# A change to a kernel

A Trainium2 kernel in raw Bass. Each change is traced through the code before it is run; then its result is given, and at the end why.

## The inputs

From the reference program:

~~~python
D_MODEL = 1024
BATCH = 1
SEQ = 512
DEPTH = 2
GRID_W = 64
CTX_LEN = 256
HEAD_DIM = 64
MIX_HALF = D_MODEL // 2
N_MOD = 9
D_FF = ((8 * D_MODEL // 3 + 127) // 128) * 128
EPS = 1e-6
ROPE_THETA = 10000.0
NEG = -1e30
N_EVEN = (DEPTH + 1) // 2
N_ODD = DEPTH // 2
A_HEADS = MIX_HALF // HEAD_DIM
A_KV_HEADS = A_HEADS // 4
WINDOW = 128
A_BLOCK = 128
A_W = A_HEADS * HEAD_DIM
A_KV = A_KV_HEADS * HEAD_DIM
B_GROUPS = MIX_HALF // HEAD_DIM
B_CHUNK = 128
B_W = B_GROUPS * HEAD_DIM
EVEN_SPLIT = [A_W, A_W + A_KV, A_W + 2 * A_KV, A_W + 2 * A_KV + B_W]
EVEN_IN = A_W + 2 * A_KV + 2 * B_W
EVEN_MIX = A_W + B_W
POOL_WINDOWS = (2, 4, 8, 16)
C_GROUPS = len(POOL_WINDOWS)
C_W = MIX_HALF
C_GROUP_W = C_W // C_GROUPS
D_HEADS = MIX_HALF // HEAD_DIM
D_W = D_HEADS * HEAD_DIM
NA_ROWS = 8
NA_COLS = 16
ODD_SPLIT = [C_W, C_W + D_W, C_W + 2 * D_W]
ODD_IN = C_W + 3 * D_W
ODD_MIX = C_W + D_W
DEPTH_2 = 1
HEAD_DIM_2 = 128
DN_HEADS = D_MODEL // 256
CONV_WIDTH = 4
CHUNK = 64
def setup_inputs(seed=0):
    out = dict(first_inputs(seed))
    for name, value in second_inputs(seed + 1).items():
        if name != "x":
            out[name + "_2"] = value
    return out
def setup_inputs(seed=0):
    import zlib
    import numpy as np
    out = dict(_drawn_inputs(seed))
    spreads = {}
    factors = {'ctx': 2.836,
     'a_q_gain': 8.0,
     'a_k_gain': 8.0,
     'a_sink': 8.0,
     'b_v_gain': 7.67,
     'b_bias': 3.44,
     'c_scale': 2.851,
     'd_q_gain': 8.0,
     'd_k_gain': 8.0,
     'd_rpb': 8.0,
     'norm_w_2': 5.685,
     'dn_dt_bias_2': 8.0,
     'dn_norm_w_2': 8.0,
     'q_norm_w_2': 8.0,
     'k_norm_w_2': 8.0}
    for name, (base, spread) in spreads.items():
        noise = np.random.default_rng([zlib.crc32(name.encode()), seed]).standard_normal(out[name].shape)
        drawn = base * np.exp(spread * noise) if base else spread * noise
        out[name] = jnp.asarray(drawn.astype(out[name].dtype))
    for name, factor in factors.items():
        out[name] = (out[name] * factor).astype(out[name].dtype)
    return out
~~~

## The kernel

This version passes the check below. Parts that the changes do not touch are left out, as marked.

~~~python
import concourse.bass as bass
from concourse import mybir
import math
import numpy as np
from contextlib import ExitStack
P = 128
D = 1024
KD = D // P
TX, TC = 512, 256
T = TX + TC
TZ = T + 2
ZROW = T + 64
SHIFT = T
# ... lines 14 to 26 left out
HF = TX - P
# ... lines 28 to 61 left out
        self.steps, self.s, self.banks, self.waits = UNITS, None, None, None
        self.first = k == 0 and stage.name.endswith("up0")
# ... lines 64 to 79 left out
    second = [Stage("dn_in", 12, KD, "x"), Stage("dn_z", 4, KD, "x"), Stage("gates_dn", 8, KD, "x")]
# ... lines 81 to 111 left out
    assert sum(len(x) for x in mods.values()) == NMODS
    return tiles, ada, mods
def build(nc, t):
# ... lines 115 to 117 left out
    ST = {s.name: s for s in STAGES}
# ... lines 119 to 121 left out
    with ctx:
# ... lines 123 to 127 left out
        def sb(name, at, shape, dt=f32):
# ... lines 129 to 138 left out
        R_AT = region(R_SIZE)
        SCR_AT = region(words(4, T))
# ... lines 141 to 166 left out
        cols = small("cols", [64])
# ... lines 168 to 176 left out
        psum = ctx.enter_context(nc.psum_tensor("psum", [P, 4096], f32))
        assert place["at"] <= nc.sbuf_usable_end, place["at"]
        AQ, AK, BV, DQ, DK, CS, NW2, DNW, QN, KN, SINK, QS = 0, 1, 2, 6, 7, 8, 12, 20, 21, 24, 27, 43
# ... lines 180 to 230 left out
        ox = sb("ox", R_AT, [8, TX])
        okv = sb("okv", R_AT + words(8, TX), [8, T])
# ... lines 233 to 238 left out
        nbias = sb("nbias", o2 + words(6, 512), [2, 768])
        o3 = o2 + words(6, 512) + words(2, 768)
        od_pt = sb("od_pt", o3, [2, 512])
        PADP = TX + 16
        pa = sb("pa", o3, [3, PADP])
        wpool = sb("wpool", o3 + words(3, PADP), [4, P])
        orr = sb("orr", o3 + words(3, PADP) + words(4, P), [80])
        assert o3 + words(3, PADP) + words(4, P) + words(80) <= R_AT + words(23, T)
        assert 2 * 512 <= 3 * PADP
        od_s = sb("od_s", SCR_AT, [3, 512])
# ... lines 249 to 298 left out
        def S(name):
            if name not in made:
                made[name] = ctx.enter_context(nc.semaphore(name))
            return made[name]
        raw_loaded = [S(f"raw_loaded{c}") if c % 2 == 0 else S(f"ada_loaded{c}") for c in range(2 * NRAW)]
        w_hi, w_lo, tile_done, drained = S("w_hi"), S("w_lo"), S("tile_done"), S("drained")
# ... lines 305 to 313 left out
        DR, SILU, last_in, slot, banks = {}, {}, {}, 1, {}
        DUOS = []
        READS, COPIES = [0], [0]
# ... lines 317 to 430 left out
        for at in [(PROD[0].n, 0), (PROD[1].n, 0)]:
# ... lines 432 to 460 left out
        assert [j for n in ORDER for j in MODS_AHEAD[n]] == list(range(NMODS))
        def all_drained(stage):
            return DR[stage.n[-1]]
# ... lines 464 to 662 left out
        SQ_ALL = 2
        NSUM, ADA_ACC, MOD_AT = 3072, 3072, 3072
        NPS = {k: 0 if k in (2, 3) else 2048 for k in range(7)}
# ... lines 666 to 732 left out
        def operand_lo(dve, k, c, scale, shifts=None):
# ... lines 734 to 742 left out
        EVEN, ODD, GROUPS = (5, UNITS + 1), (0, 3), ((5, 7), (2, 5), (0, 2))
# ... lines 744 to 1171 left out
        def ffn_act(act, f):
# ... lines 1173 to 1175 left out
            for up, down, pairs in ffn_parts(f):
                def silu(n, j):
# ... lines 1178 to 1186 left out
                    else:
                        act.wait_ge(gate_scaled, pairs + j // 2 + 1)
                        for g, _, _, a in up.parts:
                            part = to[:, a:a + (TX, TC)[g]]
                            last = nc.scalar.activation(part, part, ACT.Silu,
                                                        bias=gshift[:, j // 2 % 2, g:g + 1])
# ... lines 1193 to 1201 left out
        def ffn_dve(dve, f):
# ... lines 1203 to 1206 left out
            for up, down, pairs in ffn_parts(f):
                def hidden(n, j):
                    jj, b = j // 2, j // 2 % 2
                    p, gate = scr[:, 2 + b, 0:tok], scr[:, b, 0:tok]
                    if f < 3:
# ... lines 1212 to 1214 left out
                        to = p if j % 2 else gate
                        ins = nc.vector.tensor_tensor(to, acc(n, 0, T), rf[:, 0:T], ALU.mult)
# ... lines 1217 to 1221 left out
                        for g, _, _, a in up.parts:
                            part = slice(a, a + (TX, TC)[g])
                            ins = nc.vector.scalar_tensor_tensor(p[:, part], p[:, part],
                                                                 acc(n, SHIFT + g, SHIFT + g + 1), gate[:, part],
                                                                 ALU.add, ALU.mult)
                    else:
# ... lines 1228 to 1231 left out
                        ins = nc.vector.tensor_tensor(p, gate, acc(n, 0, tok), ALU.mult)
# ... lines 1233 to 1303 left out
        def mod_finish(dve, layer, kind, c, both, ins):
            m = mod[:, layer, kind, c, 0:both]
            if kind % 3 == 1:
                link(dve, "dve", ins)
                ins = nc.vector.scalar_tensor_tensor(amul[:, layer, kind // 3, c, 0:both], m, 1.0,
                                                     bc(ngain[:, layer, kind // 3, c], [P, 4, both]),
                                                     ALU.add, ALU.mult)
            elif kind in (2, 8):
                link(dve, "dve", ins)
                ins = nc.vector.tensor_scalar(m, m, 0.5, None, ALU.mult)
# ... lines 1314 to 1452 left out
        def group(name, items, mean, sq, rr, early=0):
# ... lines 1454 to 1490 left out
        def head_roots(act, gr):
            act.wait_ge(hn_mm, gr.items[-1].k + 1)
            nc.scalar.activation(gr.rr[:, 0, 0:gr.total], psum[:, gr.sums:gr.sums + gr.total], ACT.Sqrt,
                                 bias=eps_c[:, 0:1], scale=gr.mean).then_inc(hn_sd, 1)
# ... lines 1495 to 1524 left out
        at_qk, at_s, at_e, at_p, at_t, at_pc, at_pv, at_o = [S("att_" + x) for x in
            ("scores", "scores_read", "exp", "probs", "transposed", "probs_t", "pv", "out")]
        O0, PT0 = 3072, 2048
        class Unit:
            def __init__(self, keys, segs, vals, out, s, pt):
                self.keys, self.segs, self.vals, self.out, self.s, self.pt = keys, segs, vals, out, s, pt
            def scores(self, c, w):
                return psum[:, 1024 + c:1024 + c + w]
            def probs(self, c, w):
                return self.s[:, self.i % 2, c:c + w]
            def sums(self):
                return psum[:, O0:O0 + P]
# ... lines 1537 to 1539 left out
        total = {"u": 0}
# ... lines 1541 to 1591 left out
        def att_dve(dve, name, fill, settle):
            us = units[name]
            def scale_scores(u):
                w, k = len(u.vals) * P, u.u % 4
                dve.wait_ge(at_qk, u.u + 1)
                if u.i > 1:
                    dve.wait_ge(at_t, u.u - 1)
                for c, cw, m, scale in u.segs:
                    ins = nc.vector.scalar_tensor_tensor(u.probs(c, cw), u.scores(c, cw), scale, m,
                                                         ALU.mult, ALU.add)
                link(dve, "dve", ins)
                link(dve, "dve", nc.vector.reduce_max(nmx[:, k:k + 1], u.probs(0, w), AX.X))
                nc.vector.tensor_scalar(nmx[:, k:k + 1], nmx[:, k:k + 1], -1.0, None, ALU.mult).then_inc(at_s, 1)
            def divide(u):
                w, k = len(u.vals) * P, u.u % 4
                dve.wait_ge(at_e, u.u + 1)
                link(dve, "dve", nc.vector.reciprocal(rinv[:, k:k + 1], rsum[:, k:k + 1]))
                nc.vector.tensor_scalar(u.probs(0, w), u.probs(0, w), rinv[:, k:k + 1], None,
                                        ALU.mult).then_inc(at_p, 1)
# ... lines 1611 to 1637 left out
        class Along:
# ... lines 1639 to 1641 left out
            def take(self, count, within=False):
                part = self.units[self.at:self.at + count]
                if within:
                    part = [u for u in part if u[:2] == part[0][:2]]
# ... lines 1646 to 1665 left out
        class EvenUnit:
# ... lines 1667 to 1692 left out
            def scores(self, c, w):
                return psum[:, self.own_s + c:self.own_s + c + w]
# ... lines 1695 to 1736 left out
        def qk_root(act, i):
            act.wait_ge(e_sum, i + 1)
            if i < 2:
                nc.scalar.activation(er[:, 6 * i:6 * i + 6], psum[:, E_SUM + 6 * i:E_SUM + 6 * i + 6], ACT.Sqrt,
                                     bias=eps_c[:, 0:1], scale=1.0 / 64).then_inc(e_root, 1)
            else:
                c = 12 * i - 12
                nc.scalar.activation(er[:, c:c + 12], psum[:, E_SUM + c:E_SUM + c + 12], ACT.Sqrt,
                                     bias=eps_c[:, 2:3], scale=1.0).then_inc(e_root, 1)
# ... lines 1746 to 1803 left out
        def beside_act(act, run, i, count):
# ... lines 1805 to 1826 left out
            if i in VV_GAIN:
                k = VV_GAIN[i]
                nc.scalar.activation(row(k), row(k), ACT.Copy, scale=cols[:, BV + k:BV + k + 1]).then_inc(v_gained, 1)
            if i == VV_ROOT:
                act.wait_ge(v_sum, 4)
                nc.scalar.activation(vr[:], psum[:, E_SUM + 64:E_SUM + 112], ACT.Sqrt,
                                     bias=eps_c[:, 0:1], scale=1.0 / 64).then_inc(e_root, 1)
# ... lines 1834 to 1891 left out
        def cat_hi(act, j):
# ... lines 1893 to 1895 left out
            else:
                act.wait_ge(at_o, 12 * (c - 4) + 12)
# ... lines 1898 to 1907 left out
        def even_pe(pe):
# ... lines 1909 to 1943 left out
            pe.wait_ge(drained, all_drained(EQ))
            pe.wait_ge(ev_mask_in, 16)
            def score(i):
                u = EUNITS[i]
                pe.wait_ge(zq_lo, i + 1)
                if i == SECOND_S:
                    pe.wait_ge(drained, all_drained(EU))
                elif i:
                    pe.wait_ge(at_e, i if i < SECOND_S else i - 1)
                for (k_hi, k_lo), c, w in u.keys:
                    masks = u.mask_pe if c == 512 else []
                    nc.tensor.matmul(u.scores(c, w), u.place, k_hi, start=True, stop=False)
                    last = nc.tensor.matmul(u.scores(c, w), u.place, k_lo, start=False, stop=not masks)
                    for at, m in masks:
                        last = nc.tensor.matmul(u.scores(at, P), ident[:], ev_mask[:, m:m + P], start=False,
                                                stop=(at, m) == masks[-1])
                last.then_inc(at_qk, 1)
            def transposes(i):
                u = EUNITS[i]
                pe.wait_ge(at_p, i + 1)
                if i >= 1:
                    pe.wait_ge(at_pc, i)
                for j in range(len(u.vals)):
                    last = nc.tensor.transpose(psum[:, E_PT + j * P:E_PT + (j + 1) * P],
                                               u.probs()[:, j * P:(j + 1) * P], ident[:])
                last.then_inc(at_t, 1)
            def values(i):
                pair = EUNITS[i:i + 2]
                pe.wait_ge(at_pc, i + 2)
                if i >= 2:
                    pe.wait_ge(at_o, i)
                tiles = len(pair[0].vals)
                for j in range(tiles):
                    for u in pair:
                        last = nc.tensor.matmul(psum[u.r, E_OUT:E_OUT + P], u.vals[j],
                                                ev_pt[:, u.u % 2, j * P:(j + 1) * P],
                                                start=j == 0, stop=j == tiles - 1)
                last.then_inc(at_pv, 2)
# ... lines 1982 to 2005 left out
        def even_act(act):
# ... lines 2007 to 2016 left out
            for turn in range(EV_TURNS):
# ... lines 2018 to 2020 left out
                if turn in (2, 3):
                    act.wait_ge(e_rope, turn)
                    nc.scalar.activation(kh[:, turn - 2, :], ev[:, KROW + turn - 2, :], ACT.Copy).then_inc(ek_hi, 1)
# ... lines 2024 to 2030 left out
            for i in range(NE + 2):
                if i < NE:
                    u = EUNITS[i]
                    act.wait_ge(at_s, i + 1)
                    nc.scalar.activation(u.probs(), u.scores(u.c0, u.w), ACT.Exp, bias=nmx[:, u.k:u.k + 1],
                                         scale=er[:, u.factor:u.factor + 1],
                                         accum_out=rsum[:, u.k:u.k + 1]).then_inc(at_e, 1)
                    nc.scalar.activation(esink[:, u.k:u.k + 1], cols[:, SINK + u.hd:SINK + u.hd + 1], ACT.Exp,
                                         bias=nmx[:, u.k:u.k + 1]).then_inc(at_sink, 1)
                if 1 <= i < NE - 3:
                    act.wait_ge(at_qk, i)
                    query_hi(i + 3)
                if 1 <= i <= NE:
                    u = EUNITS[i - 1]
                    act.wait_ge(at_t, i)
                    if i >= 3:
                        act.wait_ge(at_pv, (i - 1) // 2 * 2)
                    nc.scalar.activation(ev_pt[:, u.u % 2, 0:u.w], psum[:, E_PT:E_PT + u.w], ACT.Copy).then_inc(at_pc, 1)
                if i >= 3 and i % 2:
                    u = EUNITS[i - 3]
                    act.wait_ge(at_pv, i - 1)
                    nc.scalar.activation(u.pair_out, psum[:, E_OUT:E_OUT + P], ACT.Copy).then_inc(at_o, 2)
# ... lines 2053 to 2057 left out
        def even_dve(dve):
            def along(n, k):
                if k == 2:
                    dve.wait_ge(n_r, 2)
                    nc.vector.tensor_scalar(permqe[:], perm_a[:], cols[:, AQ:AQ + 1], None, ALU.mult).then_inc(e_perm, 1)
                    link(dve, "dve", nc.vector.tensor_scalar(nsinks[:], cols[:, SINK:SINK + 8], -1.0, None, ALU.mult))
# ... lines 2064 to 2090 left out
            def divide(i):
                u = EUNITS[i]
                r = slice(u.k, u.k + 1)
                dve.wait_ge(at_sink, i + 1)
                link(dve, "dve", nc.vector.tensor_tensor(rsum[:, r], rsum[:, r], esink[:, r], ALU.add))
                link(dve, "dve", nc.vector.reciprocal(rinv[:, r], rsum[:, r]))
                nc.vector.tensor_scalar(u.probs(), u.probs(), rinv[:, r], None, ALU.mult).then_inc(at_p, 1)
            def maximum(i):
                u = EUNITS[i]
                m = nmx[:, u.k:u.k + 1]
                dve.wait_ge(at_qk, i + 1)
                if u.masks:
                    link(dve, "dve", nc.vector.tensor_tensor(u.masks[0], u.masks[0], u.masks[1], ALU.add))
                link(dve, "dve", nc.vector.reduce_max(m, u.scores(u.c0, u.w), AX.X))
                nc.vector.tensor_scalar(m, m, er[:, 48 + u.factor:49 + u.factor], nsinks[:, u.hd:u.hd + 1],
                                        ALU.mult, ALU.min).then_inc(at_s, 1)
            dve.wait_ge(ev_mask_in, 16)
            for i in range(NE + 2):
                if SECOND_S <= i < NE:
                    maximum(i)
                if 1 <= i <= NE:
                    divide(i - 1)
                if i < SECOND_S:
                    maximum(i)
                if i - 1 in VV_STEPS:
                    vv_rows_dve(dve, VV_STEPS[i - 1])
                if i - 1 in MIX_STEPS:
                    mix_dve(dve, MIX_STEPS[i - 1])
                beside_dve(dve, run, i, chunks_at(i - 1) if i else 0)
                if i - 1 in CAT_STEPS:
                    cat_lo(dve, CAT_STEPS[i - 1])
            cat_lo(dve, 7)
            dve.wait_ge(mod_done, 12)
            form_dve(dve, 2, EO, lambda c, g: mod[:, 0, 5, c, g:g + 1])
# ... lines 2125 to 2135 stand in the diff
            return ap.rearrange("p (r c) -> p r c", c=GW)
        def columns_first(ap):
            return ap.rearrange("p (c r) -> p r c", r=GH)
# ... lines 2139 to 2196 stand in the diff
            return 2 * k + 2
        def turned(m, part):
            return 4 * m + 2 * part + 1
        def copied(m, part):
            return 4 * m + 2 * part + 2
        def kv_done(m, v):
            return DR[OKV0.n[v]] if m == 0 else DR[OKV.n[2 * m - 2 + v]]
        def odd_pool(pool):
# ... lines 2205 to 2222 stand in the diff
            if g == 3:
                pe.wait_ge(pool_cp, 1)
            nc.tensor.matmul(psum[:, POOL_AT[g]:POOL_AT[g] + TX], wpool[:, g, :], ox[:, g, :],
                             start=True, stop=True).then_inc(pool_mm, 1)
        def pool_copy(act, g):
            act.wait_ge(pool_mm, g + 1)
            nc.scalar.activation(h[:, 2 * g:2 * g + 2, TX:T], psum[:, POOL_AT[g]:POOL_AT[g] + TX]
                                 .rearrange("p (a n) -> p a n", a=2), ACT.Copy,
                                 scale=cols[:, CS + g:CS + g + 1]).then_inc(pool_cp, 1)
        def q_square(act, m):
            act.wait_ge(drained, DR[OX.n[4 + m]])
            if m >= 2:
                act.wait_ge(o_sum, m - 1)
            nc.scalar.activation(osq[:, m % 2, 0:TX], ox[:, 4 + m, :], ACT.Square).then_inc(o_sq, 1)
        def q_sum(pe, m):
            pe.wait_ge(o_sq, m + 1)
            for n in range(4):
                c = O_AUX + 8 * m + 2 * n
                last = token_sums(c, query_tile(osq[:, m % 2, 0:TX], n), sel64[:, 18:20])
            last.then_inc(o_sum, 1)
        def k_square(act, m):
            act.wait_ge(drained, kv_done(m, 0))
            act.wait_ge(o_sum, 3 + m)
            if m >= 2:
                act.wait_ge(o_spr, 2 * m - 2)
            nc.scalar.activation(osq[:, m % 2, :], okv[:, m, :], ACT.Square).then_inc(o_sq, 1)
        def k_sum(pe, m):
            pe.wait_ge(o_sq, 5 + m)
            if m:
                pe.wait_ge(o_vals, copied(m - 1, 1))
            else:
                pe.wait_ge(o_factors, roots(0))
            for a in range(6):
                c = O_AUX + 2 * a
                last = token_sums(c, osq[:, m % 2, a * P:(a + 1) * P], sel64[:, 18:20])
            last.then_inc(o_sum, 1)
        def od_factors(k):
            return orr[:, 0:32] if k == 0 else orr[:, 20 + 12 * k:32 + 12 * k]
        def od_root(act, k):
            act.wait_ge(o_sum, 4 + k)
            if k:
                act.wait_ge(o_factors, factors(k - 1))
            f = od_factors(k)
            nc.scalar.activation(f, psum[:, O_AUX:O_AUX + f.shape[-1]], ACT.Sqrt,
                                 bias=eps_c[:, 0:1], scale=1.0 / 64).then_inc(o_factors, 1)
        def od_reciprocal(dve, k):
            dve.wait_ge(o_factors, roots(k))
            nc.vector.reciprocal(od_factors(k), od_factors(k)).then_inc(o_factors, 1)
        def k_repeat(act, m):
            act.wait_ge(o_factors, factors(m + 1))
            nc.scalar.activation(osq[:, m % 2, :].rearrange("p (n d) -> p n d", n=12),
                                 od_factors(m + 1).unsqueeze(2).to_broadcast([P, 12, 64]),
                                 ACT.Copy).then_inc(o_rep, 1)
# ... lines 2276 to 2294 stand in the diff
                pe.wait_ge(o_vals, copied(m, 0))
            else:
                pe.wait_ge(drained, kv_done(m, 1))
                pe.wait_ge(o_kn, 2 * m + 2)
            first, end = SPANS[part]
            for a in range(first, end):
                c = O_AUX + (a - first) * P
                last = nc.tensor.transpose(psum[:, c:c + P], okv[:, 4 + m, a * P:(a + 1) * P], ident[:])
            last.then_inc(o_vals, 1)
        def v_copy(act, m, part):
            act.wait_ge(o_vals, turned(m, part))
            first, end = SPANS[part]
            nc.scalar.activation(ovt[:, first:end, m * P:(m + 1) * P], psum[:, O_AUX:O_AUX + (end - first) * P]
                                 .rearrange("p (a n) -> p a n", n=P), ACT.Copy).then_inc(o_vals, 1)
        def out_chunk(pe, q):
            pe.wait_ge(o_cat_lo, q + 1)
            for n in OO.n[0:2]:
                if q == 0:
                    weights_ready(pe, n)
                last = chunk_products(OO, n, q, zh, zl)
                if q == KD - 1:
                    last.then_inc(tile_done, 1)
        def cat_source(c):
            if c < 4:
                return h[:, 2 * c:2 * c + 2, TX:T], lambda ap: ap.rearrange("p (a n) -> p a n", a=2)
            return columns_first(ox[:, c, :]), rows_first
        def odd_cat_hi(act, c):
            if c == 0:
                act.wait_ge(tile_done, done(OKV.n[-1]))
            if c < 4:
                act.wait_ge(pool_cp, c + 1)
            else:
                act.wait_ge(at_o, OU0 + 8 * (c - 4) + 8)
            x, like = cat_source(c)
            nc.scalar.activation(like(zh[:, c, TC:T]), x, ACT.Copy).then_inc(o_cat_hi, 1)
# ... lines 2330 to 2333 left out
        def odd_pe(pe):
# ... lines 2335 to 2347 left out
            products(pe, OX, zh, zl, ready=operand_ready, side=beside_chunk, then=border, early=zl_early)
# ... lines 2349 to 2352 left out
                q_sum(pe, 2 + k)
            products(pe, OKV0, zh, zl, then=later)
            run = Along(OKV)
            for turn, count in enumerate(OD_BEFORE):
                if turn == 1:
                    k_sum(pe, 0)
                if turn in (2, 3):
                    odd_spread(pe, 0, turn - 2)
                if turn == 4:
                    v_turn(pe, 0, 0)
# ... lines 2363 to 2421 stand in the diff
            def along(n, k):
                if k == 0:
                    norm_logs(act, 4)
                    norm_roots(act, 4)
                if k >= 6:
                    q_square(act, k - 6)
            act_tiles(act, OX, along)
            def later(n, k):
                for g in ((0, 1), (2, 3))[k]:
# ... lines 2431 to 2433 left out
            run = Along(OKV)
            for turn, count in enumerate(OD_BEFORE):
                if turn == 0:
                    k_square(act, 0)
                    od_root(act, 0)
                if turn == 1:
                    od_root(act, 1)
                    k_repeat(act, 0)
                if turn == 4:
# ... lines 2443 to 2478 stand in the diff
        def beside_splits(eng, run, count, beside):
            for s, k, q in run.take(count):
                if q == 0:
                    beside(eng, s.n[k])
        def odd_dve(dve):
            link(dve, "dve", nc.vector.tensor_scalar(cols[:, DK:DK + 1], cols[:, DK:DK + 1], cols[:, DQ:DQ + 1], 0.125,
                                                     ALU.mult, ALU.mult))
            def drain_columns(stage, n, dst, turned=0):
                dve.wait_ge(tile_done, done(n))
                for g, s, e, a in stage.parts:
                    x, to, f = acc(n, a, a + e - s), dst[:, s:e], rf[:, TC:T] if g == 0 else rf[:, 0:TC]
                    if g:
                        ins = nc.vector.tensor_tensor(to, x, f, ALU.mult)
                        continue
                    x, to, f = rows_first(x), columns_first(to), rows_first(f)
                    for first, end in ((turned, GW), (0, turned))[:1 + (turned > 0)]:
                        at = (first - turned) % GW
                        ins = nc.vector.tensor_tensor(to[:, :, at:at + end - first], x[:, :, first:end],
                                                      f[:, :, first:end], ALU.mult)
                link(dve, "dve", ins)
                for g, s, e, a in stage.parts:
                    ins = nc.vector.tensor_scalar(dst[:, s:e], dst[:, s:e], acc(n, SHIFT + g, SHIFT + g + 1), None,
                                                  ALU.add)
                ins.then_inc(drained, 1)
            def pool_group(g):
                if g == 0:
                    dve.wait_ge(drained, DR[OX.n[3]])
# ... lines 2506 to 2509 left out
                link(dve, "dve", nc.vector.tensor_copy(pa[:, 0, 8:8 + TX], ox[:, g, :]))
# ... lines 2511 to 2519 left out
                nc.vector.tensor_tensor(ox[:, g, :], mean, ox[:, g, :], ALU.subtract).then_inc(pool_in, 1)
                dve.wait_ge(pool_in, g + 1)
            def first_drains(n, k):
                if k == 0:
                    norm_factors(dve, 4)
                if k < 4:
                    drain_row(dve, OX, n, ox[:, k])
                else:
                    drain_columns(OX, n, ox[:, k], turned=8)
                    pool_group(k - 4)
            dve_tiles(dve, OX, first_drains)
            dve_tiles(dve, OKV0, lambda n, k: drain_columns(OKV0, n, okv[:, 4 * k]))
            def drain_kv(k):
                drain_columns(OKV, OKV.n[k], okv[:, k % 2 * 4 + k // 2 + 1])
            run = Along(OKV)
            for turn, count in enumerate(OD_BEFORE):
                if turn in (0, 1):
                    od_reciprocal(dve, turn)
                if turn in (2, 3):
                    odd_k_norm(dve, 0, turn - 2)
                beside_splits(dve, run, count, lo_beside)
# ... lines 2541 to 2550 stand in the diff
                nc.vector.tensor_scalar(m, m, -1.0, None, ALU.mult).then_inc(at_s, 1)
            def divide(u):
                r = slice(u.k, u.k + 1)
# ... lines 2554 to 2575 stand in the diff
        DI, DZ, GD = ST["dn_in"], ST["dn_z"], ST["gates_dn"]
        SW = [ST[f"swa{hd}_in"] for hd in range(4)]
        BD, SZ, GS, BS, OU = ST["br_dn"], ST["swa_z"], ST["gates_swa"], ST["br_swa"], ST["out"]
        dn_loaded, DN_IN = consts, OD_IN + 32
        conv_d, conv_s, ba_mm, ba_w, z_silu, gates_d, dn_fin, dn_hi, dn_lo = [S(x) for x in
            ("conv_done", "conv_silu", "ba_sum", "ba_split", "z_silu", "decay_done",
             "dn_gated", "dn_hi", "dn_lo")]
        s_zero, x_out = S("state_zero"), S("x_put_away_and_back")
        dmask_loaded = ev_mask_in
        g_sig, sz_silu = S("gates_sig"), S("swz_silu")
# ... lines 2586 to 2588 left out
        BETA, SPX, SPM, SPE, GG, EAL, NAB = 0, 1, 2, 3, 4, 5, 6
        SM = 7
        def along_pe(pe, run, count, then=None):
            for s, k, q in run.take(count):
                n = s.n[k]
                if q == 0:
                    weights_ready(pe, n)
                xh, xl = (odnh, odnl) if s is BD else (zh, zl)
                last = chunk_products(s, n, q, xh, xl)
                if q == s.chunks - 1:
                    last.then_inc(tile_done, 1)
                    if then:
                        then(s, k)
        def along_act(act, run, count, use):
# ... lines 2603 to 2605 left out
            for s, k, q in run.take(count):
                if q == 0:
                    hi_beside(act, s.n[k])
# ... lines 2609 to 2614 left out
        def along_dve(dve, run, count, drain):
            drain_late(run, drain)
            for s, k, q in run.take(count):
                if q == 0:
                    drain_late(run, drain)
                    lo_beside(dve, s.n[k])
# ... lines 2621 to 2649 left out
        def dn_pool(pool):
            pool.wait_ge(drained, all_drained(ST["ffn3_down2"]))
# ... lines 2652 to 2657 left out
        C = slice(0, 64)
        CHUNKS = (slice(0, 64), slice(64, 128))
# ... lines 2660 to 2850 left out
        def dn_pair_dve(dve, pair, fill):
# ... lines 2852 to 2854 left out
            def done(ins, name, a):
                ins.then_inc(dd.sem, 1)
# ... lines 2857 to 3028 left out
        def dn_dve(dve):
            dve.wait_ge(tile_done, done(DI.n[0] - 1))
            link(dve, "dve", nc.vector.memset(dn[:, :, 0:4], 0.0))
            def conv(n, m):
# ... lines 3033 to 3039 left out
                for j in range(1, 4):
                    ins = nc.vector.scalar_tensor_tensor(c, dn[:, m, 1 + j:1 + j + TX], wconv[:, m, j:j + 1], c,
# ... lines 3042 to 3074 left out
            ins = nc.vector.tensor_tensor(row(GG), row(SPX), mid(dncol[:, EAL, 0:4], 4), ALU.mult)
# ... lines 3076 to 3111 left out
        def sw_units(hd):
            us = []
            x = sx[hd % 2]
            for b in range(4):
                s = slice(b * P, (b + 1) * P)
                keys = [(x[:, 0, s], x[:, 3, :], 0, TX), (x[:, 1, s], x[:, 4, s], TX, P),
# ... lines 3118 to 3123 left out
                us.append(Unit(keys=keys, segs=sg, s=sw_s, pt=sw_pt, out=out,
                               vals=[svt[:, 0, a, :] for a in range(4)] + [svt[:, 1, b, :], svt[:, 2, b, :]]))
            return us
        for hd in range(4):
# ... lines 3128 to 3173 left out
        def sw_q_log(act, hd):
            act.wait_ge(sw_sum, 3 * hd + 3)
            nc.scalar.activation(swr[:, hd % 2, :], psum[:, SW_SUMS:SW_SUMS + 12], ACT.Ln,
                                 bias=eps_c[:, 3:4], scale=1.0).then_inc(sw_log, 1)
        def sw_k_factors(act, hd):
            for i in range(3):
                act.wait_ge(sw_ksum, 3 * hd + i + 1)
                link(act, "act", nc.scalar.activation(k_squared(i), psum[:, SW_KSUM[i]:SW_KSUM[i] + TX], ACT.Ln,
                                                      bias=eps_c[:, 0:1], scale=1.0 / P))
# ... lines 3183 to 3308 left out
        def tail_pe(pe):
# ... lines 3310 to 3312 left out
            def transpose_chunk(c):
# ... lines 3314 to 3316 left out
                for a in range(4):
                    to = row_bank(c // 4, a) + c % 4 * P
# ... lines 3319 to 3468 left out
        for first in heads:
# ... lines 3470 to 3496 left out
    j, at = i // 32, i % 32 * 16 + i // 32 * 4
# ... lines 3498 to 3524 left out
    first = [0, 2, 1, 3]
# ... lines 3526 to 3537 left out
        for j, (at, pairs) in enumerate(PARTS[i]):
# ... lines 3539 to 3573 left out
    cols = [np.tile(f["a_q_gain"][0], 2)[:, None], np.tile(f["a_k_gain"][0], 2)[:, None],
            down(f["b_v_gain"][0]), np.tile(f["d_q_gain"][0], 2)[:, None], np.tile(f["d_k_gain"][0], 2)[:, None],
            down(f["c_scale"][0]), down(f["norm_w_2"][0]), down(f["dn_norm_w_2"][0]),
            down(f["q_norm_w_2"][0]), down(f["k_norm_w_2"][0]), wide(f["a_sink"][0]),
            wide(f["dn_a_log_2"][0]), wide(f["dn_dt_bias_2"][0]),
            down(f["q_norm_w_2"][0][:, np.r_[16:32, 0:16, 32:P]])]
# ... lines 3580 to 3593 left out
~~~

## The check

Each version is built for the chip and then run in the instruction-level simulator with its race detector on. The run must end, and the outputs must be finite and agree with the reference within bounds. A version can fail by a data race, a semaphore race, a deadlock, NaN or inf, wrong values, a read of memory that it has not written, or a refusal by the build. The simulator fills memory that was never written with NaN and refuses most reads of bytes that still belong to an earlier tile.

## Change 1, to the kernel above

~~~diff
--- before.py
+++ after.py
@@ -2125,11 +2125,15 @@
         OX, OKV0, OKV, OO = ST["od_in_x"], ST["od_in_kv0"], ST["od_in_kv"], ST["od_out"]
         od_loaded, OD_IN = consts, EV_IN + 32
         nb_in = [S("nb_or_swa_loaded0"), S("nb_or_swa_loaded1")]
-        q_padded = S("odd_query_padded")
         pool_in, pool_mm, pool_cp = S("pooled"), S("pool_sum"), S("pool_copied")
         o_sq, o_sum, o_factors, o_rep, o_spr, o_kn, o_vals, o_cat_hi, o_cat_lo = [S("odd_" + x) for x in
             ("sq", "sum", "factors", "repeated", "spread", "k_normed", "values_turned", "cat_hi", "cat_lo")]
-        O_S, O_PT, O_AUX, O_OUT = (2048, 512), 2560, 3072, (3584, 1536)
+        O_S, O_PT, O_OUT = (2048, 3072), 2560, 3584
+        O_AUX = O_S[1]
+        def aux_at(m, part):
+            return O_S[0] if m and part else O_AUX
+        def nb_room(m):
+            return ox[:, 0:3, :].rearrange("p a n -> p (a n)").rearrange("p (j n) -> p j n", j=2) if m % 2 else nbias
         POOL_AT = (2048, 2560, 3584, 2048)
         GW, GH = 64, 8
         def rows_first(ap):
@@ -2139,58 +2143,55 @@
         def query_tile(ap, n):
             return ap[:, n * P:(n + 1) * P]
         OD_BEFORE = (2, 1, 1, 1, 1)
-        OD_CHUNKS = [2] * 18 + [1] * 6
+        OD_CHUNKS = [4] * 9 + [2] * 3
         class OddUnit:
             def __init__(self, i):
-                self.i, self.u, self.hd, self.n = i, total["u"] + i, i // 4, i % 4
-                self.pair = i >= len(OD_CHUNKS) + 2
-                self.second = i > len(OD_CHUNKS) + 2
-                self.m, self.k = self.hd // 2, self.u % 4
-                self.r = slice(self.hd % 2 * 64, self.hd % 2 * 64 + 64)
-                k = okv[:, self.m, :]
+                self.i, self.u = i, total["u"] + i
+                self.m, self.n, self.side = i // 8, i % 8 // 2, i % 2
+                self.hd, self.k = 2 * self.m + self.side, self.u % 4
+                r = self.r = slice(64 * self.side, 64 * self.side + 64)
+                k = okv[r, self.m, :]
+                bias = nb_room(self.m)[:, self.side]
                 if self.n < 3:
-                    at, self.bias = self.n * P, nbias[:, self.hd % 2, 0:512]
+                    at, self.bias = self.n * P, bias[:, 0:512]
                     self.keys = [(k[:, at:at + 256], 0, 256), (k[:, TX:T], 256, 256)]
                     tiles = (self.n, self.n + 1, 4, 5)
                 else:
-                    self.bias = nbias[:, self.hd % 2, 256:768]
+                    self.bias = bias[:, 256:768]
                     self.keys = [(k[:, TX:T], 0, 256), (k[:, 0:P], 256, P), (k[:, 3 * P:TX], 256 + P, P)]
                     tiles = (4, 5, 0, 3)
-                v = self.m * P + self.r.start
+                v = self.m * P + r.start
                 self.vals = [ovt[:, a, v:v + 64] for a in tiles]
-                self.half = slice(64 * (i % 2), 64 * (i % 2) + 64)
-                self.query = query_tile(ox[:, self.m if self.hd % 2 else 4 + self.m, :], self.n)
+                self.query = query_tile(ox[r, 4 + self.m, :], self.n)
                 if self.n < 3:
                     self.out = [(0, 64 + self.n * P, P)]
                 else:
                     self.out = [(0, 448, 64), (64, 0, 64)]
-                self.scale = orr[:, 8 * self.m + 2 * self.n + self.hd % 2:8 * self.m + 2 * self.n + self.hd % 2 + 1]
+                self.scale = orr[:, 8 * self.m + 2 * self.n + self.side:8 * self.m + 2 * self.n + self.side + 1]
             def scores(self):
-                at = O_S[self.pair and self.i % 2]
-                return psum[:, at:at + 512]
+                return psum[:, O_S[self.side]:O_S[self.side] + 512]
             def probs(self):
-                return od_s[:, self.i % 3, :]
+                return od_s[:, self.i % 4, :] if self.i % 4 < 3 else ox[:, 3, :]
             def sums(self):
-                at = O_OUT[self.pair and self.i // 2 % 2]
-                return psum[self.half, at:at + P]
+                return psum[self.r, O_OUT:O_OUT + P]
         OUNITS = [OddUnit(i) for i in range(32)]
-        NO = len(OUNITS)
+        OPAIRS = [OUNITS[i:i + 2] for i in range(0, 32, 2)]
+        NO, NOP = len(OUNITS), len(OPAIRS)
         OU0 = total["u"]
         total["u"] += NO
         NU_ODD = total["u"]
         assert sum(OD_BEFORE) + sum(OD_CHUNKS) == OKV.tiles * KD
-        OD_END = [next(i for i in range(24) if sum(OD_BEFORE) + sum(OD_CHUNKS[:i + 1]) >= KD * (k + 1))
+        OD_END = [next(i for i in range(12) if sum(OD_BEFORE) + sum(OD_CHUNKS[:i + 1]) >= KD * (k + 1))
                   for k in range(OKV.tiles)]
         def od_chunks(i):
             return OD_CHUNKS[i] if i < len(OD_CHUNKS) else 0
         OD_DRAIN = {e + 1: k for k, e in enumerate(OD_END)}
-        K_SQUARE, K_SUM, K_FACTOR, K_SPREAD, K_LATER = [
-            {e + a: k // 2 + 1 for k, e in enumerate(OD_END) if k % 2 == 0} for a in (2, 3, 4, 5, 6)]
-        V_TURN, V_LATER = [{max(OD_END[2 * m] + 7, OD_END[2 * m + 1] + 2) + a: m + 1 for m in range(3)}
-                           for a in (0, 1)]
-        assert max(V_LATER) < len(OD_CHUNKS) + 3 and max(K_LATER) < len(OD_CHUNKS)
-        OD_CAT = {25: (0, 1), 26: (2, 3), 27: (4,), 28: (5,), 29: (6,)}
-        OD_OUT = {27: 0, 28: 1, 29: 2, 30: 3, 31: 4, 32: 5, 33: 6}
+        K_SQUARE, K_SUM, K_SPREAD = [{OD_END[k] + a: k // 2 + 1 for k in (0, 2, 4)} for a in (1, 2, 3)]
+        V_TURN = {OD_END[k] + 2: k // 2 + 1 for k in (1, 3, 5)}
+        V_LATER, V_LAST = {OD_END[k] + 3: k // 2 + 1 for k in (1, 3)}, OD_END[5] + 2
+        assert all(p < 4 * m for p, m in K_SPREAD.items()) and V_LAST < 14
+        OD_CAT = {12: (0, 1), 13: (2, 3, 4), 14: (5, 6)}
+        OD_OUT = {13: (0, 1), 14: (2, 3), 15: (4, 5), 16: (6,)}
         def roots(k):
             return 2 * k + 1
         def factors(k):
@@ -2205,18 +2206,13 @@
             pool.wait_ge(tile_done, done(OX.n[0] - 1))
             pool.dma_start(wpool[:], t["wpool"]).then_inc(od_loaded, 16)
             pool.dma_start(pcnt[:], t["c_pcnt"]).then_inc(od_loaded, 16)
-            for hd in range(2):
-                pool.dma_start(nbias[:, hd % 2, :], t["nbias"][hd]).then_inc(nb_in[hd % 2], 16)
-            pool.wait_ge(pool_mm, 4)
-            for m in range(4):
-                nc.gpsimd.memset(ox[0:64, m, :], 0.0)
-                pool.wait_ge(o_sq, m + 1)
-                nc.gpsimd.tensor_copy(ox[64:128, m, :], ox[64:128, 4 + m, :]).then_inc(q_padded, 1)
-                pool.wait_ge(q_padded, 2 * m + 1)
-                nc.gpsimd.memset(ox[64:128, 4 + m, :], 0.0).then_inc(q_padded, 1)
-            for hd in range(2, 8):
-                pool.wait_ge(at_s, OU0 + 4 * (hd - 1))
-                pool.dma_start(nbias[:, hd % 2, :], t["nbias"][hd]).then_inc(nb_in[hd % 2], 16)
+            for hd in range(8):
+                m = hd // 2
+                if m == 1:
+                    pool.wait_ge(pool_mm, 4)
+                if m >= 2:
+                    pool.wait_ge(at_s, OU0 + 8 * (m - 1))
+                pool.dma_start(nb_room(m)[:, hd % 2], t["nbias"][hd]).then_inc(nb_in[m % 2], 16)
         def pool_sum(pe, g):
             pe.wait_ge(od_loaded, OD_IN)
             pe.wait_ge(pool_in, g + 1)
@@ -2276,19 +2272,19 @@
         SPANS = ((0, 4), (4, 6))
         def odd_spread(pe, m, part):
             pe.wait_ge(o_rep, m + 1)
-            if part:
-                pe.wait_ge(o_kn, 2 * m + 1)
+            if part and not m:
+                pe.wait_ge(o_kn, 1)
             first, end = SPANS[part]
             for a in range(first, end):
-                c = O_AUX + (a - first) * P
+                c = aux_at(m, part) + (a - first) * P
                 last = nc.tensor.matmul(psum[:, c:c + P], osq[:, m % 2, a * P:(a + 1) * P], ident[:],
                                         start=True, stop=True)
             last.then_inc(o_spr, 1)
         def odd_k_norm(dve, m, part):
             dve.wait_ge(o_spr, 2 * m + part + 1)
             first, end = SPANS[part]
-            k = okv[:, m, first * P:end * P]
-            nc.vector.scalar_tensor_tensor(k, k, cols[:, DK:DK + 1], psum[:, O_AUX:O_AUX + (end - first) * P],
+            k, c = okv[:, m, first * P:end * P], aux_at(m, part)
+            nc.vector.scalar_tensor_tensor(k, k, cols[:, DK:DK + 1], psum[:, c:c + (end - first) * P],
                                            ALU.mult, ALU.mult).then_inc(o_kn, 1)
         def v_turn(pe, m, part):
             if part:
@@ -2363,59 +2359,75 @@
                 chunks_pe(pe, run, count)
             v_turn(pe, 0, 1)
             pe.wait_ge(pool_cp, 4)
-            def score(i):
-                u = OUNITS[i]
-                if i % 4 == 0:
-                    pe.wait_ge(q_padded, 2 * u.m + 2)
-                    pe.wait_ge(o_kn, 2 * u.m + 2)
-                if i == len(OD_CHUNKS) + 3:
-                    pe.wait_ge(drained, all_drained(OKV))
-                if i:
-                    pe.wait_ge(at_s, u.u - u.second)
-                for k, c, w in u.keys:
-                    last = nc.tensor.matmul(u.scores()[:, c:c + w], u.query, k, start=True, stop=True)
-                last.then_inc(at_qk, 1)
-            def transposes(i):
-                u = OUNITS[i]
+            pe.wait_ge(drained, DR[OX.n[-1]])
+            def score(p):
+                pair = OPAIRS[p]
+                m = pair[0].m
+                if p % 4 == 0:
+                    pe.wait_ge(o_kn, 2 * m + 2)
+                if p == 0:
+                    pe.wait_ge(o_vals, copied(0, 1))
+                else:
+                    pe.wait_ge(at_s, pair[0].u)
+                if p - 1 in K_SUM:
+                    pe.wait_ge(o_factors, roots(K_SUM[p - 1] + 1))
+                if p - 1 in V_TURN:
+                    pe.wait_ge(o_vals, copied(V_TURN[p - 1], p - 1 == V_LAST))
+                if p - 1 in V_LATER:
+                    pe.wait_ge(o_vals, copied(V_LATER[p - 1], 1))
+                for j in range(len(pair[0].keys)):
+                    for u in pair:
+                        k, c, w = u.keys[j]
+                        last = nc.tensor.matmul(u.scores()[:, c:c + w], u.query, k, start=True, stop=True)
+                last.then_inc(at_qk, 2)
+            def transposes(u):
                 pe.wait_ge(at_p, u.u + 1)
-                if i:
+                if u.i:
                     pe.wait_ge(at_pc, u.u)
                 for j in range(4):
                     last = nc.tensor.transpose(psum[:, O_PT + j * P:O_PT + (j + 1) * P],
                                                u.probs()[:, j * P:(j + 1) * P], ident[:])
                 last.then_inc(at_t, 1)
-            def values(i):
-                pair = OUNITS[i:i + 2]
-                pe.wait_ge(at_pc, pair[1].u + 1)
-                if i % 8 == 0:
-                    pe.wait_ge(o_vals, copied(pair[0].m, 1))
-                if i:
-                    pe.wait_ge(at_o, pair[0].u - 2 * pair[0].second)
+            def values(pair):
+                first, second = pair
+                pe.wait_ge(at_pc, second.u + 1)
+                if first.i % 8 == 0:
+                    pe.wait_ge(o_vals, copied(first.m, 1))
+                if first.i:
+                    pe.wait_ge(at_o, first.u)
                 for j in range(4):
                     for u in pair:
-                        last = nc.tensor.matmul(u.sums(), u.vals[j], od_pt[:, u.i % 2, j * P:(j + 1) * P],
+                        last = nc.tensor.matmul(u.sums(), u.vals[j], od_pt[:, u.side, j * P:(j + 1) * P],
                                                 start=j == 0, stop=j == 3)
                 last.then_inc(at_pv, 2)
-            for i in range(NO + 3):
-                if i < NO:
-                    score(i)
-                if i in K_SUM:
-                    k_sum(pe, K_SUM[i])
-                along_pe(pe, run, od_chunks(i))
-                if i >= 4 and i % 2 == 0:
-                    values(i - 4)
-                if 2 <= i < NO + 2:
-                    transposes(i - 2)
-                if i in K_SPREAD:
-                    odd_spread(pe, K_SPREAD[i], 0)
-                if i in K_LATER:
-                    odd_spread(pe, K_LATER[i], 1)
-                if i in V_TURN:
-                    v_turn(pe, V_TURN[i], 0)
-                if i in V_LATER:
-                    v_turn(pe, V_LATER[i], 1)
-                if i in OD_OUT:
-                    out_chunk(pe, OD_OUT[i])
+            def between_scores(p):
+                if p in K_SUM or p in K_SPREAD or p in V_TURN or p in V_LATER:
+                    pe.wait_ge(at_s, OPAIRS[p][1].u + 1)
+                if p in K_SUM:
+                    k_sum(pe, K_SUM[p])
+                if p in K_SPREAD:
+                    odd_spread(pe, K_SPREAD[p], 0)
+                    odd_spread(pe, K_SPREAD[p], 1)
+                if p in V_TURN:
+                    v_turn(pe, V_TURN[p], 0)
+                if p in V_LATER:
+                    v_turn(pe, V_LATER[p], 1)
+            for p in range(NOP + 2):
+                if p < NOP:
+                    score(p)
+                along_pe(pe, run, od_chunks(p) // 2)
+                if p >= 2:
+                    values(OPAIRS[p - 2])
+                if 1 <= p <= NOP:
+                    transposes(OPAIRS[p - 1][0])
+                between_scores(p)
+                along_pe(pe, run, od_chunks(p) // 2)
+                for q in OD_OUT.get(p, ()):
+                    out_chunk(pe, q)
+                if 1 <= p <= NOP:
+                    transposes(OPAIRS[p - 1][1])
+                if p == V_LAST:
+                    v_turn(pe, V_TURN[p], 1)
             out_chunk(pe, KD - 1)
             products(pe, OO, zh, zl, first=2)
         def odd_act(act):
@@ -2443,36 +2455,40 @@
                     v_copy(act, 0, 0)
                 beside_splits(act, run, count, hi_beside)
             v_copy(act, 0, 1)
-            for i in range(NO + 3):
-                if i < NO:
-                    u = OUNITS[i]
+            def copy_turned(u):
+                act.wait_ge(at_t, u.u + 1)
+                if u.i >= 2:
+                    act.wait_ge(at_pv, OU0 + u.i // 2 * 2)
+                nc.scalar.activation(od_pt[:, u.side, :], psum[:, O_PT:O_PT + 512], ACT.Copy).then_inc(at_pc, 1)
+            for p in range(NOP + 2):
+                for u in OPAIRS[p] if p < NOP else ():
                     act.wait_ge(at_s, u.u + 1)
                     nc.scalar.activation(u.probs(), u.probs(), ACT.Exp, bias=nmx[:, u.k:u.k + 1],
                                          accum_out=rsum[:, u.k:u.k + 1]).then_inc(at_e, 1)
-                beside_splits(act, run, od_chunks(i), hi_beside)
-                if 2 <= i < NO + 2:
-                    u = OUNITS[i - 2]
-                    act.wait_ge(at_t, u.u + 1)
-                    if i >= 4:
-                        act.wait_ge(at_pv, OU0 + u.i // 2 * 2)
-                    nc.scalar.activation(od_pt[:, i % 2, :], psum[:, O_PT:O_PT + 512], ACT.Copy).then_inc(at_pc, 1)
-                if i >= 4 and i % 2 == 0:
-                    act.wait_ge(at_pv, OU0 + i - 2)
-                    for u in OUNITS[i - 4:i - 2]:
-                        for c, to, w in u.out:
-                            ins = nc.scalar.activation(ox[u.r, 4 + u.m, to:to + w], u.sums()[:, c:c + w], ACT.Copy)
+                if p >= 2:
+                    u = OPAIRS[p - 2][0]
+                    act.wait_ge(at_pv, u.u + 2)
+                    for c, to, w in u.out:
+                        ins = nc.scalar.activation(ox[:, 4 + u.m, to:to + w], psum[:, O_OUT + c:O_OUT + c + w], ACT.Copy)
                     ins.then_inc(at_o, 2)
-                if i in K_SQUARE:
-                    k_square(act, K_SQUARE[i])
-                if i in K_SUM:
-                    od_root(act, K_SUM[i] + 1)
-                if i in K_FACTOR:
-                    k_repeat(act, K_FACTOR[i])
-                if i in V_TURN:
-                    v_copy(act, V_TURN[i], 0)
-                if i in V_LATER:
-                    v_copy(act, V_LATER[i], 1)
-                for c in OD_CAT.get(i, ()):
+                if 1 <= p <= NOP:
+                    copy_turned(OPAIRS[p - 1][0])
+                if p in K_SUM:
+                    od_root(act, K_SUM[p] + 1)
+                if p in V_TURN:
+                    v_copy(act, V_TURN[p], 0)
+                if p in V_LATER:
+                    v_copy(act, V_LATER[p], 1)
+                beside_splits(act, run, od_chunks(p), hi_beside)
+                if 1 <= p <= NOP:
+                    copy_turned(OPAIRS[p - 1][1])
+                if p == V_LAST:
+                    v_copy(act, V_TURN[p], 1)
+                if p in K_SUM:
+                    k_repeat(act, K_SUM[p])
+                if p in K_SQUARE:
+                    k_square(act, K_SQUARE[p])
+                for c in OD_CAT.get(p, ()):
                     odd_cat_hi(act, c)
             odd_cat_hi(act, KD - 1)
             act_tiles(act, OO, squares_of(act, 5, OO))
@@ -2541,10 +2557,10 @@
             def scale_scores(u):
                 m = nmx[:, u.k:u.k + 1]
                 dve.wait_ge(at_qk, u.u + 1)
-                if u.i > 2:
-                    dve.wait_ge(at_t, u.u - 2)
+                if u.i > 3:
+                    dve.wait_ge(at_t, u.u - 3)
                 if u.n == 0:
-                    dve.wait_ge(nb_in[u.hd % 2], 16 * (u.hd // 2 + 1))
+                    dve.wait_ge(nb_in[u.m % 2], 32 * (u.m // 2 + 1))
                 link(dve, "dve", nc.vector.scalar_tensor_tensor(u.probs(), u.scores(), u.scale, u.bias,
                                                                 ALU.mult, ALU.add))
                 link(dve, "dve", nc.vector.reduce_max(m, u.probs(), AX.X))
@@ -2554,22 +2570,23 @@
                 dve.wait_ge(at_e, u.u + 1)
                 link(dve, "dve", nc.vector.reciprocal(rinv[:, r], rsum[:, r]))
                 nc.vector.tensor_scalar(u.probs(), u.probs(), rinv[:, r], None, ALU.mult).then_inc(at_p, 1)
-            for i in range(NO + 3):
-                if i < NO:
-                    scale_scores(OUNITS[i])
-                if 1 <= i <= NO:
-                    divide(OUNITS[i - 1])
-                if i in OD_DRAIN:
-                    drain_kv(OD_DRAIN[i])
-                if i in K_FACTOR:
-                    od_reciprocal(dve, K_FACTOR[i] + 1)
-                if i in K_SPREAD:
-                    odd_k_norm(dve, K_SPREAD[i], 0)
-                if i in K_LATER:
-                    odd_k_norm(dve, K_LATER[i], 1)
-                beside_splits(dve, run, od_chunks(i), lo_beside)
-                for c in OD_CAT.get(i - 1, ()):
+            for p in range(NOP + 2):
+                if p < NOP:
+                    for u in OPAIRS[p]:
+                        scale_scores(u)
+                    divide(OPAIRS[p][0])
+                if p in K_SPREAD:
+                    odd_k_norm(dve, K_SPREAD[p], 0)
+                    odd_k_norm(dve, K_SPREAD[p], 1)
+                if p in OD_DRAIN:
+                    drain_kv(OD_DRAIN[p])
+                for c in OD_CAT.get(p - 1, ()):
                     odd_cat_lo(dve, c)
+                beside_splits(dve, run, od_chunks(p), lo_beside)
+                if p < NOP:
+                    divide(OPAIRS[p][1])
+                if p in K_SUM:
+                    od_reciprocal(dve, K_SUM[p] + 1)
             odd_cat_lo(dve, KD - 1)
             dve.wait_ge(mod_done, 30)
             drain_residual(dve, OO, lambda c, g: mod[:, 1, 5, c, g:g + 1], 5)
~~~

### Trace

1. Hunks in order.
- Constants: `q_padded` goes. `O_S=(2048, 3072)`, `O_AUX=O_S[1]`, one `O_OUT` at 3584. `nb_room` puts odd-m bias in `ox[:, 0:3]`.
- OddUnit: units pair by head side with 64-partition operands. Probs have four slots, the fourth being `ox[:, 3, :]`. The step tables are rebuilt over 16 pairs.
- `odd_pool`: padding copies go, and bias loads run in pairs on `nb_in[m % 2]`.
- `odd_spread`/`odd_k_norm`: part 1 uses bank 4 for m>0.
- PE, ACT and DVE loops run per pair. `at_qk` rises by 2 and one copy evacuates both heads.

2. Tables. Chunks are 6 + 36 + 6 = 48. The running total is 10, 14, 18, 22, 26, 30, 34, 38, 42, 44, 46, 48, so `OD_END = [0,2,4,6,8,11]`.
- `OD_DRAIN = {1:0, 3:1, 5:2, 7:3, 9:4, 12:5}`.
- `K_SQUARE` is {1,5,9}, `K_SUM` {2,6,10} and `K_SPREAD` {3,7,11}.
- `V_TURN` is {4,8,13}, `V_LATER` {5,9}, `V_LAST` 13.
- The asserts hold: 3<4, 7<8, 11<12, 13<14. The auxiliary steps never share a p.

3. Score operands. `ox[r, 4+m]` and `okv[r, m]` start on the same partition, 0 or 64, both legal row tiles. The removed zero padding selected the same 64 rows. Do two row tiles meet in one bank? Side 0 writes bank 4 and side 1 bank 6, so the Trainium skill's different-row-tile collision cannot arise within a pair. The increment is on the last matmul, and matmuls complete in program order.

4. Is the query written before score(0)? The old wait was `q_padded`; its replacement is `pe.wait_ge(drained, DR[OX.n[-1]])`, which covers every tile of OX. Pool banks 4, 5 and 7 are covered by `pe.wait_ge(pool_cp, 4)`, and bank 6 by `copied(0, 1)`.

5. Does an output overwrite a query still needed? ACT at p writes pair p-2 into columns 64+128n to 192+128n, touching query tiles n and n+1. It waits `at_pv >= u.u + 2`, given by values(p-2), which follows score(p) on PE. Tile n+1 was scored at p-1. For n=3 the pieces lie in tiles 3 and 0, both scored. The 128-partition copy matches the two `u.r` halves.

6. Bias rooms. `ox[:, 0:3]` holds 1536 words, which is 2×768. Its old reader is the pool matmul, and `pool.wait_ge(pool_mm, 4)` precedes the m=1 loads. m=2 waits for OU0+8, so units 0–7 have read nbias; m=3 waits OU0+16, freeing the ox room. DVE waits 32, 32, 64, 64, the full sum of both DMAs each time, so a partial count cannot pass. Each semaphore still ends at 64, as before.

7. Probs slots. Unit i reuses the slot of i-4, needing `at_t >= u.u-3`, as written. At p=2, units 4 and 5 need transposes of units 0 and 1, issued by PE at p=1. `ox[:, 3]` is first written for unit 3, after `at_qk`, which follows the pool waits; the bias room ends at row 2. nmx, rsum and rinv rotate by 4 under the same chain.

8. Bank 6 sharing. `between_scores` waits `at_s` of the second unit, so both score banks have been read.
- K_SUM at p=2: score(3) waits `roots(2)=5`, which is od_root(2) done reading.
- Spread at p=3 writes banks 6 and 4; score(4) waits `o_kn >= 4`, both norms. The same holds for 7→8 and 11→12.
- V_TURN at 4: score(5) waits copied(1,0). V_LATER at 5: score(6) waits copied(1,1).
- p=13: the second turn waits copied(3,0), and score(14) waits copied(3,1).
For m=0 both spread parts use O_AUX and the kept `o_kn >= 1` wait separates them.

9. Semaphores written by two engines. `o_factors` alternates, since od_root(k) waits factors(k-1). `o_vals` alternates as well: copied(m-1,1) is reached at score(6) and score(10) before the next m's turn at 8 and 13.

10. Banks 5 and 7. Transposes wait `at_pc >= u.u`, the previous copy. values waits `at_o >= first.u`, the preceding pairs' evacuation. od_pt by side waits `at_pv >= OU0 + u.i//2*2`, the previous pair's products. Each is exact.

11. The removed wait `drained, all_drained(OKV)` guarded the OKV accumulators against the late scores and outputs in banks 1 and 3; `out_chunk` reuses banks 0 and 2. Does PE now enter them early? At p=13 `between_scores` calls v_turn(3,0), which waits `drained, kv_done(3, 1)`, the last OKV tile, before out_chunk(0). It is still covered. The late banks 1 and 3 are no longer used for scores or outputs.

12. Deadlock over weight splits. ACT now runs `beside_splits` after the output copy and the first turned copy. The worry is a PE chunk needing that split before values(p-2). Tile starts are at chunks 8, 16, 24, 32, 40. At p=0, 2, 4, 6, 8 the chunks are 6–9, 14–17, 22–25, 30–33, 38–41, so each start lies in the second half. PE has by then issued values, the first transposes and `between_scores`. Everything ACT awaits before its split precedes that point. DVE before its split awaits at_e, the spread and earlier tiles, also available. The bodies of hi_beside and lo_beside are left out; the printed order holds even without lookahead.

13. Deadlock in the rest.
- p=1: k_square(1) waits tile 0's drain, on DVE at p=1.
- p=2: k_repeat waits od_reciprocal(2) at the end of DVE p=2, which waits od_root(2) and the second exp, both earlier on ACT.
- p=3: PE spread waits that k_repeat.
- p=13: PE awaits o_cat_lo 2. DVE gives it at p=13 from ACT's cat_hi at p=12, after exp 13, whose scores are already issued.
- p=14, 15, 16 need 4, 6 and 7; DVE supplies 5 at p=14 and 7 at p=15.
- p=17: values(15), ACT's copy, then cat 7 outside the loop.

14. Later reuse of osq: k_square(2) at p=5 waits `o_sum` 5 and `o_spr` 2, releasing slot 0. k_square(3) at p=9 waits 6 and 4, releasing slot 1. Totals of all `at_*` counters stay at 32.

15. Weighing. No printed line yields a fault. The riskiest new access is bank 6 shared among scores, sums, spreads and turned values; the waits at the head of `score(p)` and in `between_scores` close every case traced. The residual risk is in the hidden split helpers. The forecast is a pass.

Verdict before the run: it passes the check (chance of passing: 85 in 100).

### Result

The version passed the check. It also gave the right result on a Trainium2 chip.

## Why change 1 passed

A near version failed with a semaphore race:

~~~text
SemaphoreRace: DVE (I-12091) waits for semaphore $198 nb_or_swa_loaded0 >= 16, which can be met by Pool (I-1595) (incremented it to 16) and also by Pool (I-1598) (incremented it to 32): on hardware the wait may pass after either.
~~~

From that version to this one:

~~~diff
--- before.py
+++ after.py
@@ -2213,5 +2213,5 @@
                 if m >= 2:
                     pool.wait_ge(at_s, OU0 + 8 * (m - 1))
-                pool.dma_start(nb_room(m)[:, hd % 2], t["nbias"][hd]).then_inc(nb_in[hd % 2], 16)
+                pool.dma_start(nb_room(m)[:, hd % 2], t["nbias"][hd]).then_inc(nb_in[m % 2], 16)
         def pool_sum(pe, g):
             pe.wait_ge(od_loaded, OD_IN)
@@ -2561,5 +2561,5 @@
                     dve.wait_ge(at_t, u.u - 3)
                 if u.n == 0:
-                    dve.wait_ge(nb_in[u.hd % 2], 16 * (u.hd // 2 + 1))
+                    dve.wait_ge(nb_in[u.m % 2], 32 * (u.m // 2 + 1))
                 link(dve, "dve", nc.vector.scalar_tensor_tensor(u.probs(), u.scores(), u.scale, u.bias,
                                                                 ALU.mult, ALU.add))
~~~

The easiest place to break was the bias load. `nb_room` gives head pair m=1 its own buffer, so its loads wait only for `pool.wait_ge(pool_mm, 4)`. They no longer wait for any attention unit, and can be in flight before DVE's first bias wait.

The near version kept `nb_in[hd % 2]`. Heads 0 and 2 then both raise `nb_or_swa_loaded0`, to 16 and 32, with nothing ordering head 2's increment behind DVE's wait for 16 or behind head 0's increment. The message reports exactly this: that wait can be met by Pool I-1595 or I-1598, likely the loads of heads 0 and 2.

The kernel before the change used the same indexing. There `pool.wait_ge(at_s, OU0 + 4 * (hd - 1))` held head 2 until DVE had passed the wait.

The passing version increments `nb_in[m % 2]` and waits for `32 * (u.m // 2 + 1)`. Only both loads of a pair reach 32. The next pair on that semaphore, two later, is held by `pool.wait_ge(at_s, OU0 + 8 * (m - 1))`, where m is that later pair, until after DVE's waits for the earlier one.

The rule follows from the message: a later load's increment must not be able to meet a wait in place of the one that the wait is for. The Trainium skill's DMA page agrees: two DMAs in flight on one semaphore can fill each other's count.

The trace in hindsight. The forecast was right. Step 6 decided it: waits of 32, 32, 64, 64, with m=2 held for OU0+8 and m=3 for OU0+16. It used those `at_s` waits to free the buffers and did not say that they also keep later increments behind DVE's waits. Step 15 named bank 6, not this semaphore, as the riskiest place.

Step 2 is false in "The auxiliary steps never share a p": `K_SQUARE` {1,5,9} and `V_LATER` {5,9} share 5 and 9.

Step 12 left the bodies of `hi_beside` and `lo_beside` open; the result settles that they cause no deadlock here.

To carry over. When a new buffer lets a load be issued earlier than before, check every semaphore that the load shares: an increment once held behind the consumer's wait may now be able to meet it, so give loads in flight together separate semaphores or wait for their full sum.
